# A change to a kernel

A Trainium2 kernel in raw Bass. Each change is traced through the code before it is run; then its result is given, and at the end why.

## The inputs

From the reference program:

~~~python
D_MODEL = 1024
BATCH = 1
SEQ = 512
DEPTH = 1
DA_HEADS = 8
DA_DH = 64
DA_QK = DA_HEADS * 2 * DA_DH
DA_V = DA_HEADS * 2 * DA_DH
DA_QBLOCK = 128
ROPE_THETA = 10000.0
GDN_HEADS = 8
GDN_DK = 128
GDN_DV = 128
GDN_QK = GDN_HEADS * GDN_DK
GDN_VW = GDN_HEADS * GDN_DV
GDN_CONV_DIM = 2 * GDN_QK + GDN_VW
CONV_K = 5
GDN_CHUNK = 64
N_EXPERTS = 16
EXPERT_FF = 2048
CAP_FACTOR = 2
NORM_EPS = 1e-6
IN_WIDTH = 2 * DA_QK + DA_V + GDN_CONV_DIM + GDN_VW + 4 * GDN_HEADS + 2 * D_MODEL
CHUNK = 64
BAND_PREV = 8
BAND = (BAND_PREV + 1) * CHUNK
REL_CLIP = 256
N_REL = REL_CLIP + CHUNK
W_A = D_MODEL // 2
HEAD_A = 64
H_A = W_A // HEAD_A
W_B = D_MODEL // 2
HEAD_B = 64
H_B = W_B // HEAD_B
DECAY_LORA = 64
A_LORA = 64
GATE_LORA = 128
D_FF = 4 * D_MODEL
ATT_COLS = 3 * W_A
RWKV_COLS = 3 * W_B + DECAY_LORA + A_LORA + GATE_LORA
GATE_COLS = 2 * D_MODEL
IN_COLS = ATT_COLS + RWKV_COLS + GATE_COLS
RMS_EPS = 1e-6
GN_EPS = HEAD_B * 1e-5
NEG_INF = -1e30
def setup_inputs(seed=0):
    out = dict(first_inputs(seed))
    for name, value in second_inputs(seed + 1).items():
        if name != "x":
            out[name + "_2"] = value
    return out
def setup_inputs(seed=0):
    import zlib
    import numpy as np
    out = dict(_drawn_inputs(seed))
    spreads = {}
    factors = {'gdn_norm_w': 3.597,
     'lambda_q1': 3.628,
     'lambda_k1': 8.0,
     'subln_w': 2.994,
     'norm2_w': 2.814,
     'lambda_k2': 2.856}
    for name, (base, spread) in spreads.items():
        noise = np.random.default_rng([zlib.crc32(name.encode()), seed]).standard_normal(out[name].shape)
        drawn = base * np.exp(spread * noise) if base else spread * noise
        out[name] = __import__('jax').numpy.asarray(drawn.astype(out[name].dtype))
    for name, factor in factors.items():
        out[name] = (out[name] * factor).astype(out[name].dtype)
    return out
~~~

## The kernel

This version passes the check below. Parts that the changes do not touch are left out, as marked.

~~~python
import math
from contextlib import ExitStack
import numpy as np
import concourse.bass as bass
from concourse import mybir
F32 = mybir.dt.float32
F32R = mybir.dt.float32r
ALU = mybir.AluOpType
ACT = mybir.ActivationFunctionType
AX = mybir.AxisListType
P = 128
T = 512
TC = T // P
D = 1024
DC = D // P
EPS = 1e-6
AH = 8
GH = 8
# ... lines 19 to 23 left out
C_Q, C_K, C_V = 0, 1024, 2048
# ... lines 25 to 29 left out
WA = 512
# ... lines 31 to 99 left out
CHAINS = (
# ... lines 101 to 107 left out
    "w_loaded1 256, w2_loaded1 352",
    "w_loaded2 256, w2_loaded2 336",
# ... lines 110 to 117 stand in the diff
    "n1_tp 8, n2_tp 8, n3_tp 8, n4_tp 8",
    "qk_proj 16, iv_c32_0 16, ro_logits 1, up_proj 32",
    "qk_rot 16, ab_turned 1, ro_turned 2, dn_proj 16",
    "v_proj 16, iv_c16_0 2, mo_gathered 16",
    "ab_proj 1, b_qk 8, iv_c32_2 16",
    "ab_cum 1, iv_rows0 16, mo_hturned 32, b_v 8, iv_c16_2 2",
# ... lines 124 to 142 left out
    "mg_proj 32, m2_proj 32",
    "out_proj 16, o2_proj 16",
    "n1_sq 4, n2_sq 4, n3_sq 4, n4_sq 4",
    "n1_ln 1, n2_ln 1, n3_ln 1, n4_ln 1",
# ... lines 147 to 155 stand in the diff
    "at_pt 32, iv_c16_1 2, mo_y 32, pn1_r 1",
    "an_sq 4, iv_rows1 16, mo_selt 16, pn1_sq 4",
# ... lines 158 to 215 left out
    "sc_state0 6, u_masked 32",
    "sc_state1 6, s_state 6",
    "sc_t0 6, s_scaled 6",
    "sc_r0 6, s_y 8",
    "sc_t1 6, s_faded 4",
    "sc_r1 6, g_step 8",
# ... lines 222 to 234 stand in the diff
    _words = _chain.replace(",", "").split()
    _sum = 0
# ... lines 237 to 243 left out
M_X = (M_SMALL + 1830) // 8 * 8
M_HT = M_X + TC * D
M_RING = M_HT + DC * T
SLOT = DC * 256
SLOTS = 3
M_HI = M_RING + 2 * SLOT
M_DYN = M_HI + 2 * SLOT
M_END = M_DYN + 29696
def build_program(nc, a):
    ctx = ExitStack()
    with ctx:
        sbuf_at = (nc.sbuf_base + 127) // 128 * 128
        S = nc.alloc_sbuf_tensor_at("S", [P, M_END], F32, offset=sbuf_at)
        PS = ctx.enter_context(nc.psum_tensor("PS", [P, 8, 512], F32))
        sems = {}
        def sem(name):
            first = CHAIN_OF.get(name, (name, 0))[0]
            if first not in sems:
                sems[first] = ctx.enter_context(nc.semaphore(first))
            return sems[first]
        def count(name, value):
            return sem(name), value + CHAIN_OF.get(name, (name, 0))[1]
        def at(off, *shape):
            n = 1
            for s in shape:
                n *= s
            v = S[:, off:off + n]
            if len(shape) == 2:
                v = v.rearrange("p (a b) -> p a b", a=shape[0])
            elif len(shape) == 3:
                v = v.rearrange("p (a b c) -> p a b c", a=shape[0], b=shape[1])
            return v
# ... lines 276 to 300 left out
        X = at(M_X, TC, D)
        HT = at(M_HT, DC, T)
        WH = [at(M_HI + s * SLOT, DC, 256) for s in range(2)]
# ... lines 304 to 330 left out
        GCT = diag[:, 0, :]
        gct_dram = nc.dram_tensor("decay_rows", (2 * TC * 8, P), F32, kind="Internal").ap()
# ... lines 333 to 338 stand in the diff
        htl_dram = nc.dram_tensor("low_parts", (P, DC * T), F32, kind="Internal").ap()
        def load(name, src, done, value):
            where[name] = len(loads)
            loads.append((src, done, value))
# ... lines 343 to 349 stand in the diff
                load(("g", gr, j), cols(a["w_in"], c), "gp_proj", 12 * gr + 2 * (j + 1))
        for j in range(4):
            load(("z", j), cols(a["w_in"], C_Z + 256 * j), "z_proj", 2 * (j + 1))
        for k in range(4):
            for m, (w, c) in enumerate(((a["w_proj_attn"], 0), (a["w_proj_gdn"], 0),
# ... lines 355 to 369 stand in the diff
            g, o = divmod(v.offset - M_HT, SLOT)
            if g not in r_blocks:
                r_blocks[g] = nc.alloc_sbuf_tensor_at(f"r_block{g}", [P, SLOT], F32R, offset=sbuf_at + 4 * (M_HT + g * SLOT))
            return bass.AP(r_blocks[g][:, 0:1].tensor, o, [[SLOT, P]] + [list(d) for d in v.ap[1:]])
        def rounded(v):
            return r32(v).bitcast(F32)
        def after(name):
            k = turn_of[name] + 1
            if k < len(splits) and splits[k][0] == name[0] and (name[0] != "g" or splits[k][1] == name[1]):
                return splits[k]
            return None
        def half_at(o, s):
            return at(o + s * SLOT, SLOT)
        def split_act(act, name):
            if name is None:
                return
            k = turn_of[name]
            await_slot(act, name)
            if k >= 2:
                _, done, value = loads[where[splits[k - 2]]]
                act.wait_ge(*count(done, value))
            act.activation(r32(WH[k % 2]), slot_of(name), ACT.Copy).then_inc(sem("w_high"), 1)
        def split_pool(pool, name):
            if name is None:
                return
            k = turn_of[name]
            pool.wait_ge(*count("w_high", k + 1))
            w = slot_of(name)
            pool.tensor_tensor(r32(w), w, rounded(WH[k % 2]), ALU.subtract).then_inc(sem("w_low"), 1)
# ... lines 399 to 405 stand in the diff
                    if tag in ("n3", "n4"):
                        act.wait_ge(*count(s, v - TC + tc + 1))
                    elif tc == 0:
                        act.wait_ge(*count(s, v))
                act.activation(HT[:, 2 * tc:2 * tc + 2, :], grid(X[:, tc, :], 2), ACT.Square,
                               accum_out=ss[:, tc:tc + 1]).then_inc(sem(tag + "_sq"), 1)
            act.wait_ge(*count(tag + "_sq", TC))
            act.activation(lnv, ss, ACT.Ln, bias=eps, scale=1.0 / D).then_inc(sem(tag + "_ln"), 1)
            act.wait_ge(*count(tag + "_ln", 1))
            act.activation(rs, lnv, ACT.Exp, scale=-0.5).then_inc(sem(tag + "_r"), 1)
            for dc in range(DC):
                act.wait_ge(*count(tag + "_tp", dc + 1))
                out = HT[:, dc, :] if tag == "n2" else r32(HT[:, dc, :])
                act.activation(out, PS[:, dc % 2, :], ACT.Copy, scale=vec(weight, dc)).then_inc(sem(tag + "_ht"), 1)
# ... lines 420 to 424 left out
        def norm_low_dve(dve, tag, low, weight):
            for dc in range(DC):
                dve.wait_ge(*count(tag + "_ht", dc + 1))
                dve.scalar_tensor_tensor(r32(low[:, dc, :]), PS[:, dc % 2, :], vec(weight, dc), rounded(HT[:, dc, :]),
                                         ALU.mult, ALU.subtract).then_inc(sem(tag + "_lo"), 1)
        def norm_pe(pe, tag):
            pe.wait_ge(*count(tag + "_dg", TC))
            for dc in range(DC):
                if dc >= 2:
                    pe.wait_ge(*count(tag + ("_ht" if tag == "n2" else "_lo"), dc - 1))
# ... lines 435 to 442 left out
        def split_tile(pe, out, w, off, low):
            high_w, low_w = w
            for dc in range(DC):
                wh, wl = (r32(v[:, dc, off:off + P]) for v in (high_w, low_w))
                pe.matmul(out, wh, r32(HT[:, dc, :]), start=(dc == 0), stop=False)
# ... lines 448 to 466 stand in the diff
        V = at(M_DYN + 8192, TC, D)
        OA = at(M_DYN + 12288, TC, D)
        A0 = M_DYN + 20480
# ... lines 470 to 486 left out
        def attention_pe(pe):
            pe.wait_ge(*count("n1_lo", DC))
            def rotate(p):
                pe.wait_ge(*count("qk_raw", p + 1))
                if p >= 2:
                    pe.wait_ge(*count("qk_sin", p - 1))
                pe.matmul(PS[:, 2 + p % 2, :], const("rot"), qk_raw[:, p % 2, :], start=True, stop=True)\
                    .then_inc(sem("qk_rot"), 1)
            for p in range(16):
                if p % 2 == 0:
                    await_split(pe, ("qk", p // 2))
                if p >= 2:
                    pe.wait_ge(*count("qk_raw", p - 1))
                split_tile(pe, PS[:, p % 2, :], parts_of(("qk", p // 2)), P * (p % 2), HTL)\
                    .then_inc(sem("qk_proj"), 1)
# ... lines 502 to 517 stand in the diff
                    for dc in range(DC):
                        mm = pe.matmul(PS[:, 4, tc * 32:(tc + 1) * 32], rounded(src[:, dc, tc * P:(tc + 1) * P]), wab[:, dc, :],
# ... lines 520 to 527 left out
            def scores(i):
                h, qc, b = i // TC, i % TC, 2 * (i % 2)
                if i == 0:
                    pe.wait_ge(*count("qk_done", 16))
                    pe.wait_ge(*count("qk_sin", 16))
# ... lines 533 to 582 left out
        def attention_act(act):
            for p in range(16):
                if p % 2 == 0:
                    split_act(act, after(("qk", p // 2)) or ("v", 0))
                act.wait_ge(*count("qk_proj", p + 1))
                if p >= 2:
# ... lines 589 to 601 stand in the diff
            act.activation(nexp_a, row("a_log"), ACT.Exp).then_inc(sem("ab_exp"), 1)
            act.activation(tmp16b, tmp16, ACT.Exp, scale=-1.0).then_inc(sem("ab_exp"), 1)
            act.wait_ge(*count("ab_exp", 2))
            act.activation(tmp16b, tmp16b, ACT.Ln, bias=1.0).then_inc(sem("ab_ln"), 1)
            act.activation(BETA, ab[:, :, 16:32], ACT.Tanh, scale=0.5).then_inc(sem("ab_ln"), 1)
# ... lines 607 to 619 left out
            def copy_turned(i):
# ... lines 621 to 623 left out
                act.activation(pT[:, i % 2, :], PS[:, 4 + i % 2, :], ACT.Copy).then_inc(sem("at_pt"), 1)
            for s in range(A_STEPS + 2):
                if s < A_STEPS:
                    exps(s)
                if s == 1:
                    act.wait_ge(*count("ab_turned", 1))
                    act.activation(GCT[0:64, :], PS[0:64, 4, 192:320], ACT.Copy).then_inc(sem("ab_rows"), 1)
# ... lines 631 to 633 left out
            for tc in range(TC):
                act.activation(at(M_DYN + 4096 + 1024 * tc, D), OA[:, tc, :], ACT.Square).then_inc(sem("an_sq"), 1)
# ... lines 636 to 657 left out
                    .then_inc(sem("qk_sin"), 1)
# ... lines 659 to 1295 left out
        def gate_act(act):
            for d in range(2):
                act.wait_ge(*count(f"sc_second{d}", 4))
            for h in range(GH):
# ... lines 1300 to 1308 left out
                if h >= 2:
                    act.wait_ge(*count("zn_norm", h - 1))
                act.activation(ZR[:, h % 2, :], ZL[:, h % 2, :], ACT.Exp, scale=-0.5).then_inc(sem("zn_r"), 1)
            for h in range(GH):
# ... lines 1313 to 1315 left out
                if h >= 2:
                    act.wait_ge(*count("z_silu", h - 1))
                act.activation(ZT[:, h % 2, :], PS[:, h % 2, :], ACT.Tanh, scale=0.5).then_inc(sem("z_tanh"), 1)
        def gate_dve(dve):
            for h in range(GH):
                dve.wait_ge(*count("zn_r", h + 1))
                dve.tensor_tensor(OG[:, h, :], OG[:, h, :], ZR[:, h % 2, :], ALU.mult).then_inc(sem("zn_norm"), 1)
            for h in range(GH):
                dve.wait_ge(*count("z_tanh", h + 1))
                dve.scalar_tensor_tensor(ZS[:, h % 2, :], ZT[:, h % 2, :], 1.0, PS[:, h % 2, :], ALU.add, ALU.mult)\
                    .then_inc(sem("z_silu"), 1)
                dve.wait_ge(*count("z_silu", h + 1))
                dve.wait_ge(*count("zn_norm", h + 1))
                dve.scalar_tensor_tensor(OG[:, h, :], ZS[:, h % 2, :], gdn_half, OG[:, h, :], ALU.mult, ALU.mult)\
                    .then_inc(sem("z_og"), 1)
# ... lines 1331 to 1337 stand in the diff
                    (await_slot if m < 2 else await_split)(pe, ("m", k, m))
                    if k == 0 and m == 0:
                        pe.wait_ge(*count("ot_back", 16))
                        pe.wait_ge(*count("z_og", GH))
                        pe.wait_ge(*count("z_silu", GH))
                    if k:
                        pe.wait_ge(*count("mg_done", 4 * (k - 1) + (2, 4, 2, 4)[m]))
                    for j in range(2):
                        out = PS[:, 2 * m + j, :]
                        if m < 2:
                            mm = feature_tile(pe, out, slot_of(("m", k, m)), P * j, (OT2, OG)[m])
# ... lines 1349 to 1363 stand in the diff
                    split_act(act, ("m", k, 2))
                split_act(act, ("m", k, 3))
                for m in (2, 3):
                    for j in range(2):
                        act.wait_ge(*count("mg_proj", 8 * k + 2 * m + j + 1))
                        if k:
# ... lines 1370 to 1375 stand in the diff
                    for j in range(2):
# ... lines 1377 to 1396 stand in the diff
                group_pe(pe, gr)
                heads_pe(pe, gr)
# ... lines 1399 to 1437 left out
        def gate_pool(pool):
            low_parts_back(pool, 1)
            for j in range(4):
                split_pool(pool, ("z", j))
# ... lines 1442 to 1453 stand in the diff
        YE = at(E0 + 3072, D)
        SEL = at(E0 + 4096, TC, P)
# ... lines 1456 to 1491 left out
        def moe_load(eng, i, k):
            kind, e, q = chunk_kind(k)
            o = moe_ring[k % MSLOTS]
            if kind == "down":
                src, dst = wd_v[i, e, :, 4 * q:4 * q + 4, :], at(o, 4, D)
            else:
                g, kh = q
                src = (wg_v if kind == "gate" else wu_v)[i, e, :, 4 * kh:4 * kh + 4, 1024 * g:1024 * g + 1024]
                dst = at(o, 4, D)
            if not isinstance(i, int):
                src = src.rearrange("a p x n -> (a p) x n")
            eng.dma_start(dst, src).then_inc(sem(f"mo_in{k % MSLOTS}"), 16)
# ... lines 1504 to 1515 left out
        def moe_sp(sp):
            sp.wait_ge(*count("z_og", GH))
            sp.wait_ge(*count("ext_out", 16))
            sp.dma_start(w_r, a["w_router"][0].rearrange("(dc p) n -> p dc n", p=P)).then_inc(sem("router_in"), 16)
# ... lines 1520 to 1526 stand in the diff
            for tc in range(TC):
                for dc in range(DC):
                    mm = pe.matmul(PS[:, 2, tc * NE:(tc + 1) * NE], HT[:, dc, tc * P:(tc + 1) * P], w_r[:, dc, :],
# ... lines 1530 to 1535 left out
            pe.wait_ge(*count("ro_slot", 1))
            for tc in range(TC):
# ... lines 1538 to 1544 stand in the diff
            norm_dve(dve, "n2")
            dve.wait_ge(*count("ro_logits", 1))
            lg = grid(PS[:, 2, 0:TC * NE], TC)
            dve.tensor_reduce(rmax, lg, AX.X, ALU.max).then_inc(sem("ro_max"), 1)
            dve.wait_ge(*count("ro_max", 1))
            dve.tensor_tensor(LOG, lg, spread(rmax, NE), ALU.subtract).then_inc(sem("ro_shift"), 1)
            dve.wait_ge(*count("ro_exp", 1))
            dve.tensor_reduce(rsum, AFF, AX.X, ALU.add).then_inc(sem("ro_sum"), 1)
# ... lines 1553 to 1556 left out
            for tc in range(TC):
                dve.tensor_copy(ACCX[:, tc, :], X[:, tc, :]).then_inc(sem("mo_start"), 1)
# ... lines 1559 to 1647 left out
        def experts_act(act):
            with act.Fori(0, PAIRS) as i:
                act.wait_ge(*count("mo_used", i * 24))
                for dc in range(DC):
                    act.wait_ge(*count("mo_gathered", i * 2 + (dc // 4 + 1)))
                    act.activation(XE[:, dc, :], PS[:, dc // 4, (dc % 4) * P:(dc % 4 + 1) * P], ACT.Copy,
                                   scale=vec("norm2", dc)).then_inc(sem("mo_x"), 1)
# ... lines 1655 to 1665 left out
                            .then_inc(sem("mo_he"), 1)
# ... lines 1667 to 1711 left out
        def final1_act(act):
# ... lines 1713 to 1717 left out
            act.activation(lnv, ss, ACT.Ln, bias=eps, scale=1.0 / D).then_inc(sem("f1_ln"), 1)
            act.wait_ge(*count("f1_ln", 1))
            act.activation(rs, lnv, ACT.Exp, scale=-0.5).then_inc(sem("f1_r"), 1)
# ... lines 1721 to 1726 left out
        B2 = M_DYN
        loads2 = []
        where2 = {}
        def load2(name, src, dst_shape, done, value):
            where2[name] = len(loads2)
            loads2.append((src, dst_shape, done, value))
        def cols2(w, c, n=256):
            return w[0, :, c:c + n].rearrange("(dc p) n -> p dc n", p=P)
        full, part, rows2 = (DC, 256), (4, 256), (2, D)
# ... lines 1736 to 1742 stand in the diff
            for m, (w, c, shape) in enumerate(((a["proj_a_2"], 0, part), (a["proj_b_2"], 0, part),
# ... lines 1744 to 1750 stand in the diff
            load2(("d", j), a["w_down_2"][0, 256 * j:256 * (j + 1), :].rearrange("(f p) n -> p f n", p=P), rows2,
                  "dn_proj", j + 1)
        def slot2(name):
            n = where2[name]
            third = B2 + (16384 if n < where2[("m", 0, 0)] else 22528)
            return at(third if n % SLOTS == 2 else M_RING + (n % SLOTS) * SLOT, *loads2[n][1])
        LOW3 = at(B2 + 22528, DC, T)
# ... lines 1758 to 1764 stand in the diff
            return splits2[k] if k < len(splits2) else None
        def split2_act(act, name):
            k = turn2[name]
            await2(act, name)
            if k >= 2:
                _, _, done, value = loads2[where2[splits2[k - 2]]]
                act.wait_ge(*count(done, value))
            act.activation(r32(WH[k % 2]), slot2(name), ACT.Copy).then_inc(sem("w2_high"), 1)
        def splits2_pool(pool, kinds):
            for name in splits2:
                if name[0] in kinds:
                    k, w = turn2[name], slot2(name)
                    pool.wait_ge(*count("w2_high", k + 1))
                    pool.tensor_tensor(r32(w), w, rounded(WH[k % 2]), ALU.subtract).then_inc(sem("w2_low"), 1)
# ... lines 1779 to 1785 stand in the diff
        x2_dram = nc.dram_tensor("x_between", (P, TC * D), F32, kind="Internal").ap()
        toe_dram = nc.dram_tensor("bias_rows", (H2, TOE), F32, kind="Internal").ap()
        EXT = at(M_DYN + 28704, TOE)
        REV = at(M_DYN + 28704 + TOE, N_REL)
# ... lines 1790 to 1797 left out
        V2 = at(B2 + 4096, TC, WA)
# ... lines 1799 to 1807 left out
        YAT = at(M_X + 2048, 4, T)
# ... lines 1809 to 1822 left out
        def band_pe(pe):
            pe.wait_ge(*count("n3_lo", DC))
            for p in range(8):
                if p % 2 == 0:
                    await_split2(pe, ("qk", p // 2))
# ... lines 1828 to 1843 stand in the diff
                if i >= 2:
# ... lines 1845 to 1879 left out
        def band_act(act):
            for p in range(8):
                if p % 2 == 0:
                    split2_act(act, after2(("qk", p // 2)))
# ... lines 1884 to 1895 stand in the diff
                    act.wait_ge(*count("b_negmax", s + 1))
# ... lines 1897 to 1899 left out
                if s >= 2:
# ... lines 1901 to 1905 left out
                    act.activation(PT2[:, i % 2, 0:n], PS[:, 2 + i % 2, 0:n], ACT.Copy).then_inc(sem("b_pt"), 1)
            act.wait_ge(*count("x2_kept", 16))
            for m in range(4):
                act.wait_ge(*count("b_ya_turned", m + 1))
                act.activation(YAT[:, m, :], PS[:, m % 2, :], ACT.Copy).then_inc(sem("b_yat"), 1)
# ... lines 1911 to 2110 left out
        HH_ = small(2, 64)
        HT_ = small(2, 64)
# ... lines 2113 to 2228 left out
        def state_dve(dve, hf):
            def col(t, c):
                return spread(t[:, 2 * hf:2 * hf + 2, c], 64)
            for c in range(TC):
                k = TC * hf + c
                if c < TC - 1:
# ... lines 2235 to 2237 left out
                    dst = HH_ if c == 0 else HT_
# ... lines 2239 to 2257 left out
        YBT = at(B2 + 19456, 4, T)
# ... lines 2259 to 2274 left out
        def rout_act(act):
# ... lines 2276 to 2278 left out
            act.activation(gl_, gv, ACT.Ln, bias=s_gneps, scale=1.0 / 64).then_inc(sem("g_ln"), 1)
            act.wait_ge(*count("g_ln", 1))
            act.activation(gv, gl_, ACT.Exp, scale=-0.5).then_inc(sem("g_ln"), 1)
            for m in range(4):
                act.wait_ge(*count("g_turned", m + 1))
                act.activation(YBT[:, m, :], PS[:, m % 2, :], ACT.Copy).then_inc(sem("g_ybt"), 1)
        def rout_dve(dve):
# ... lines 2286 to 2288 left out
            dve.memset(s_gneps, GN_EPS).then_inc(sem("g_step"), 1)
            dve.wait_ge(*count("s_y", 2 * TC))
            dve.tensor_reduce(gm, Y32, AX.X, ALU.add).then_inc(sem("g_step"), 1)
            dve.wait_ge(*count("g_step", 2))
            dve.tensor_scalar(gm, gm, 1.0 / 64, None, ALU.mult).then_inc(sem("g_step"), 1)
            dve.wait_ge(*count("g_step", 3))
            dve.tensor_tensor(Y32, Y32, spread(gm, 64), ALU.subtract).then_inc(sem("g_cent"), 1)
            dve.wait_ge(*count("g_sq", 1))
            dve.tensor_reduce(gv, Q32, AX.X, ALU.add).then_inc(sem("g_var"), 1)
            dve.wait_ge(*count("g_ln", 2))
            dve.wait_ge(*count("g_cent", 1))
            dve.tensor_tensor(Y32, Y32, spread(gv, 64), ALU.mult).then_inc(sem("g_step"), 1)
            dve.wait_ge(*count("ln_in", 16))
            dve.wait_ge(*count("g_step", 4))
            dve.tensor_tensor(YTOK, YTOK, every(LNR[:, 0, :], TC), ALU.mult).then_inc(sem("g_step"), 1)
            dve.wait_ge(*count("g_var", 1))
            dve.tensor_tensor(Q32, VT.rearrange("p t (h i) -> p (t h) i", h=H2),
                              spread(bon.rearrange("p t h -> p (t h)"), 64), ALU.mult).then_inc(sem("g_step"), 1)
            dve.wait_ge(*count("g_step", 6))
            dve.tensor_tensor(YTOK, YTOK, every(LNR[:, 1, :], TC), ALU.add).then_inc(sem("g_step"), 1)
            dve.wait_ge(*count("g_step", 7))
            dve.tensor_tensor(YTOK, YTOK, YSQ, ALU.add).then_inc(sem("g_step"), 1)
            dve.wait_ge(*count("g_step", 8))
            dve.wait_ge(*count("g_gate", 1))
# ... lines 2313 to 2318 stand in the diff
            for k in range(4):
                for m in range(4):
                    (await2 if m < 2 else await_split2)(pe, ("m", k, m))
                    if m == 2 and k == 0:
                        pe.wait_ge(*count("low2_back", 32))
                    if k:
                        pe.wait_ge(*count("m2_done", 4 * (k - 1) + (2, 4, 2, 4)[m]))
                    for j in range(2):
                        out = PS[:, 2 * m + j, :]
                        if m < 2:
                            w, src = slot2(("m", k, m)), (YAT, YBT)[m]
                            for dc in range(4):
                                mm = pe.matmul(out, w[:, dc, P * j:P * j + P], src[:, dc, :],
                                               start=(dc == 0), stop=(dc == 3))
# ... lines 2333 to 2347 stand in the diff
                    split2_act(act, ("m", k, m))
                for m in (2, 3):
                    for j in range(2):
                        act.wait_ge(*count("m2_proj", 8 * k + 2 * m + j + 1))
                        if k:
                            act.wait_ge(*count("m2_done", 4 * (k - 1) + 2 * (m - 2) + j + 1))
# ... lines 2354 to 2379 stand in the diff
        def post_norm_act(act, tag, ready, U):
            for s, v in ready:
                act.wait_ge(*count(s, v))
            for tc in range(TC):
                if tc:
                    act.wait_ge(*count(tag + "_sq", tc))
                act.activation(SQJ, U[:, tc, :], ACT.Square, accum_out=ss[:, tc:tc + 1]).then_inc(sem(tag + "_sq"), 1)
            act.wait_ge(*count(tag + "_sq", TC))
            act.activation(lnv, ss, ACT.Ln, bias=eps, scale=1.0 / D).then_inc(sem(tag + "_ln"), 1)
            act.wait_ge(*count(tag + "_ln", 1))
            act.activation(rs, lnv, ACT.Exp, scale=-0.5).then_inc(sem(tag + "_r"), 1)
# ... lines 2391 to 2404 left out
        def ffn_pe(pe):
            pe.wait_ge(*count("pn1_x", TC))
            norm_pe(pe, "n4")
            pe.wait_ge(*count("n4_lo", DC))
            for t in range(D_FF // P):
                if t % 2 == 0:
                    await_split2(pe, ("u", t // 2))
# ... lines 2412 to 2415 left out
            for f in range(D_FF // P):
# ... lines 2417 to 2420 left out
                for n in range(8):
                    tc, half = n // 2, n % 2
# ... lines 2423 to 2446 left out
                dve.tensor_tensor(U1[:, t, :], RL[:, t % 2, :], RL[:, t % 2, :], ALU.mult).then_inc(sem("up_sq"), 1)
# ... lines 2448 to 2491 left out
        def block2_pool(pool):
# ... lines 2493 to 2496 left out
            pool.wait_ge(*count("s_y", 2 * TC))
            pool.wait_ge(*count("g_gate", 1))
# ... lines 2499 to 2505 stand in the diff
            for n, (src, shape, done, value) in enumerate(loads2):
                if n == 0:
# ... lines 2508 to 2531 left out
                if n == where2[("d", 0)]:
                    sp.wait_ge(*count("pn1_x", TC))
                    sp.dma_start(ROWF, a["rows"][2].unsqueeze(0).to_broadcast([P, D])).then_inc(sem("rowf_in"), 16)
                if n >= SLOTS:
                    sp.wait_ge(*count(loads2[n - SLOTS][2], loads2[n - SLOTS][3]))
                sp.dma_start(slot2(list(where2)[n]), src).then_inc(sem(f"w2_loaded{n % SLOTS}"), 16)
# ... lines 2538 to 2669 left out
~~~

## The check

Each version is built for the chip and then run in the instruction-level simulator with its race detector on. The run must end, and the outputs must be finite and agree with the reference within bounds. A version can fail by a data race, a semaphore race, a deadlock, NaN or inf, wrong values, a read of memory that it has not written, or a refusal by the build. The simulator fills memory that was never written with NaN and refuses most reads of bytes that still belong to an earlier tile.

## Change 1, to the kernel above

~~~diff
--- before.py
+++ after.py
@@ -110,8 +110,8 @@
     "n1_lo 8, n3_lo 8, n4_lo 8",
     "low_out 32, low2_out 32",
     "low_back 64, low2_back 32",
-    "w_high 36, w2_high 37",
-    "w_low 36, w2_low 37",
+    "w_high 40, w2_high 41",
+    "w_low 40, w2_low 41",
     "gct_out 32, ot_out 16, x2_kept 16",
     "ot_back 16, x2_back 32",
     "x_back 16, stored 64",
@@ -147,9 +147,9 @@
     "n1_r 1, n2_r 1, n3_r 1, n4_r 1",
     "n1_ht 8, n2_ht 8, n3_ht 8, n4_ht 8",
     "qk_raw 16, ab_rows 1, ro_exp 1, m2_tanh 16",
-    "v_done 16, iv_asm0 20, mo_x 64, o2_copied 16",
+    "v_done 8, iv_asm0 20, mo_x 64, o2_copied 8",
     "lam_exp 1, iv_diag0 12, b_qk_done 8, iv_low2 10, pn2_ln 1",
-    "ab_exp 2, iv_lt0 2, mo_he 32, b_v_done 8, iv_asm2 20, pn2_r 1",
+    "ab_exp 2, iv_lt0 2, mo_he 32, b_v_done 4, iv_asm2 20, pn2_r 1",
     "ab_ln 2, iv_zero0 4, b_exp 32, iv_diag2 12",
     "ab_decays 3, iv_pt0 8, b_pt 32, iv_lt2 2",
     "at_exp 64, iv_c32_1 16, mo_tanh 32, pn1_ln 1",
@@ -222,13 +222,13 @@
     "sc_faded0 4, t_bon 1",
     "sc_faded1 4, s_grown 6",
     "sc_second0 4, g_yb 1",
-    "sc_second1 4, m2_done 16",
-    "zn_norm 8, m2_sum 8",
+    "sc_second1 4, m2_done 16, m2_lo 8",
+    "zn_norm 8, m2_sum 8, m2_hi 8",
     "z_silu 8, pn1_u 4",
     "z_og 8, pn1_x 4",
-    "mg_done 16, up_sq 32",
-    "mg_sum 8, pn2_u 4",
-    "x1_done 16, pn2_x 4",
+    "mg_done 16, mg_lo 8, up_sq 32",
+    "mg_sum 8, mg_hi 8, pn2_u 4",
+    "x1_done 8, pn2_x 4",
 )
 CHAIN_OF = {}
 for _chain in CHAINS:
@@ -333,6 +333,8 @@
         ot_dram = nc.dram_tensor("attention_out", (P, 8 * T), F32, kind="Internal").ap()
         def cols(w, c):
             return w[0, :, c:c + 256].rearrange("(dc p) n -> p dc n", p=P)
+        def wide(w, c, kh, half):
+            return w[0, 512 * kh:512 * kh + 512, c + 512 * half:c + 512 * half + 512].rearrange("(dc p) n -> p dc n", p=P)
         loads = []
         where = {}
         HTL = at(M_DYN + 16384, DC, T)
@@ -343,7 +345,7 @@
         for j in range(8):
             load(("qk", j), cols(a["w_in"], C_Q + 256 * j), "qk_proj", 2 * (j + 1))
         for j in range(4):
-            load(("v", j), cols(a["w_in"], C_V + 256 * j), "v_proj", 4 * (j + 1))
+            load(("v", j), wide(a["w_in"], C_V, j % 2, j // 2), "v_proj", 4 * (j + 1))
         for gr in range(2):
             for j in range(6):
                 c = C_G + 1024 * (j // 2) + gr * 512 + 256 * (j % 2)
@@ -355,15 +357,15 @@
                                         (a["w_in"], C_GATE_A), (a["w_in"], C_GATE_G))):
                 load(("m", k, m), cols(w, c + 256 * k), "mg_proj", 8 * k + 2 * (m + 1))
         for j in range(4):
-            load(("o", j), cols(a["w_out"], 256 * j), "out_proj", 4 * (j + 1))
+            load(("o", j), wide(a["w_out"], 0, j % 2, j // 2), "out_proj", 4 * (j + 1))
         def slot_of(name):
             n = where[name]
             third = M_DYN + (12288 if n < where[("m", 0, 0)] else 26624)
-            return at(third if n % SLOTS == 2 else M_RING + (n % SLOTS) * SLOT, DC, 256)
+            return at(third if n % SLOTS == 2 else M_RING + (n % SLOTS) * SLOT, *((4, T) if name[0] in ("v", "o") else (DC, 256)))
         def await_slot(eng, name):
             n = where[name]
             eng.wait_ge(*count(f"w_loaded{n % SLOTS}", 16 * (n // SLOTS + 1)))
-        splits = [n for n in where if n[0] in ("qk", "v", "g", "z") or (n[0] == "m" and n[2] >= 2)]
+        splits = [n for n in where if n[0] in ("qk", "v", "g", "z", "o") or (n[0] == "m" and n[2] >= 2)]
         turn_of = {n: k for k, n in enumerate(splits)}
         r_blocks = {}
         def r32(v):
@@ -399,7 +401,8 @@
         def await_split(pe, name):
             pe.wait_ge(*count("w_low", turn_of[name] + 1))
         def parts_of(name):
-            return WH[turn_of[name] % 2], slot_of(name)
+            high = at(M_HI + turn_of[name] % 2 * SLOT, 4, T) if name[0] in ("v", "o") else WH[turn_of[name] % 2]
+            return high, slot_of(name)
         def norm_act(act, tag, ready, weight):
             for tc in range(TC):
                 for s, v in ready:
@@ -448,19 +451,14 @@
                 pe.matmul(out, wh, r32(low[:, dc, :]), start=False, stop=False)
                 mm = pe.matmul(out, wl, r32(HT[:, dc, :]), start=False, stop=(dc == DC - 1))
             return mm
-        def split_token_tile(pe, out, w, low, tc):
+        def wide_token_tile(pe, out, w, high, low, kh, tc):
             high_w, low_w = w
             s = slice(tc * P, (tc + 1) * P)
-            for dc in range(DC):
-                hi = r32(HT[:, dc, s])
-                pe.matmul(out, hi, r32(high_w[:, dc, :]), start=(dc == 0), stop=False)
+            for dc in range(4):
+                hi = r32(high[:, 4 * kh + dc, s])
+                pe.matmul(out, hi, r32(high_w[:, dc, :]), start=(kh == 0 and dc == 0), stop=False)
                 pe.matmul(out, hi, r32(low_w[:, dc, :]), start=False, stop=False)
-                mm = pe.matmul(out, r32(low[:, dc, s]), r32(high_w[:, dc, :]), start=False, stop=(dc == DC - 1))
-            return mm
-        def token_tile(pe, out, w, src, tc):
-            for dc in range(DC):
-                mm = pe.matmul(out, src[:, dc, tc * P:(tc + 1) * P], w[:, dc, :],
-                               start=(dc == 0), stop=(dc == DC - 1))
+                mm = pe.matmul(out, r32(low[:, 4 * kh + dc, s]), r32(high_w[:, dc, :]), start=False, stop=(kh == 1 and dc == 3))
             return mm
         QT = at(M_DYN, 8, T)
         KT = at(M_DYN + 4096, 8, T)
@@ -502,16 +500,15 @@
                 if p:
                     rotate(p - 1)
             rotate(15)
-            for p in range(16):
-                j, tc = p // 4, p % 4
-                if tc == 0:
-                    await_split(pe, ("v", j))
-                if p < 2:
+            for j in range(4):
+                half, kh = divmod(j, 2)
+                await_split(pe, ("v", j))
+                if j == 2:
                     pe.wait_ge(*count("qk_raw", 16))
-                else:
-                    pe.wait_ge(*count("v_done", p - 1))
-                split_token_tile(pe, PS[:, p % 2, 0:256], parts_of(("v", j)), HTL, tc).then_inc(sem("v_proj"), 1)
-            pe.wait_ge(*count("v_done", 16))
+                    pe.wait_ge(*count("qk_sin", 16))
+                for tc in range(TC):
+                    wide_token_tile(pe, PS[:, 4 - 4 * half + tc, :], parts_of(("v", j)), HT, HTL, kh, tc).then_inc(sem("v_proj"), 1)
+            pe.wait_ge(*count("v_done", 8))
             pe.wait_ge(*count("wab_in", 16))
             for tc in range(TC):
                 for n, src in enumerate((HT, HTL)):
@@ -589,13 +586,14 @@
                     act.wait_ge(*count("qk_rot", p - 1))
                     act.wait_ge(*count("qk_cos", p - 1))
                 act.activation(qk_raw[:, p % 2, :], PS[:, p % 2, :], ACT.Copy).then_inc(sem("qk_raw"), 1)
-            for p in range(16):
-                j, tc = p // 4, p % 4
-                if tc == 0:
-                    split_act(act, after(("v", j)))
-                act.wait_ge(*count("v_proj", p + 1))
-                act.activation(V[:, tc, 256 * j:256 * (j + 1)], PS[:, p % 2, 0:256], ACT.Copy)\
-                    .then_inc(sem("v_done"), 1)
+            for j in range(4):
+                half, kh = divmod(j, 2)
+                split_act(act, after(("v", j)))
+                for tc in range(TC):
+                    if kh:
+                        act.wait_ge(*count("v_proj", 8 * half + 4 + tc + 1))
+                        act.activation(V[:, tc, 512 * half:512 * half + 512], PS[:, 4 - 4 * half + tc, :], ACT.Copy)\
+                            .then_inc(sem("v_done"), 1)
             act.wait_ge(*count("lam_sum", 1))
             act.activation(lam_e, lam_e, ACT.Exp).then_inc(sem("lam_exp"), 1)
             act.wait_ge(*count("ab_abs", 1))
@@ -1331,7 +1329,16 @@
         OT2 = at(M_DYN, AH, T)
         MT = at(M_DYN + 4096, DC, T)
         MG_T = at(M_DYN + 8192, 4, T)
-        MG_N = at(M_DYN + 10240, 2, T)
+        MG_N = at(M_DYN + 22528, 2, T)
+        MTL = [at(M_DYN + (20480 if k < 4 else 8192) + T * k, T) for k in range(DC)]
+        def out_tile(pe, out, w, kh, tc):
+            s = slice(tc * P, (tc + 1) * P)
+            for dc in range(4):
+                hi = r32(MT[:, 4 * kh + dc, s])
+                pe.matmul(out, hi, r32(w[0][:, dc, :]), start=(kh == 0 and dc == 0), stop=False)
+                pe.matmul(out, hi, r32(w[1][:, dc, :]), start=False, stop=False)
+                mm = pe.matmul(out, r32(MTL[4 * kh + dc][:, s]), r32(w[0][:, dc, :]), start=False, stop=(kh == 1 and dc == 3))
+            return mm
         def merge_pe(pe):
             for k in range(4):
                 for m in range(4):
@@ -1349,15 +1356,13 @@
                         else:
                             mm = split_tile(pe, out, parts_of(("m", k, m)), P * j, HTL)
                         mm.then_inc(sem("mg_proj"), 1)
-            pe.wait_ge(*count("mg_sum", DC))
+            pe.wait_ge(*count("mg_lo", DC))
             pe.wait_ge(*count("mg_done", 16))
-            for p in range(16):
-                j, tc = p // 4, p % 4
-                if tc == 0:
-                    await_slot(pe, ("o", j))
-                if p >= 8:
-                    pe.wait_ge(*count("x1_done", p - 7))
-                token_tile(pe, PS[:, p % 8, 0:256], slot_of(("o", j)), MT, tc).then_inc(sem("out_proj"), 1)
+            for j in range(4):
+                half, kh = divmod(j, 2)
+                await_split(pe, ("o", j))
+                for tc in range(TC):
+                    out_tile(pe, PS[:, 4 * half + tc, :], parts_of(("o", j)), kh, tc).then_inc(sem("out_proj"), 1)
         def merge_act(act):
             for k in range(4):
                 if k:
@@ -1370,6 +1375,8 @@
                             act.wait_ge(*count("mg_done", 4 * (k - 1) + 2 * (m - 2) + j + 1))
                         act.activation(MG_T[:, 2 * (m - 2) + j, :], PS[:, 2 * m + j, :], ACT.Tanh, scale=0.5)\
                             .then_inc(sem("mg_tanh"), 1)
+            for j in range(4):
+                split_act(act, ("o", j))
         def merge_dve(dve):
             for k in range(4):
                 for m in range(2):
@@ -1377,20 +1384,23 @@
                         dve.wait_ge(*count("mg_tanh", 4 * k + 2 * m + j + 1))
                         dst = MT[:, 2 * k + j, :] if m == 0 else MG_N[:, j, :]
                         if m and k:
-                            dve.wait_ge(*count("mg_sum", 2 * k - 1 + j))
+                            dve.wait_ge(*count("mg_lo", 2 * k - 1 + j))
                         dve.scalar_tensor_tensor(dst, MG_T[:, 2 * m + j, :], 1.0, PS[:, 2 * m + j, :], ALU.add, ALU.mult)\
                             .then_inc(sem("mg_done"), 1)
                 for j in range(2):
                     dve.wait_ge(*count("mg_done", 4 * k + 3 + j))
-                    dve.tensor_tensor(MT[:, 2 * k + j, :], MT[:, 2 * k + j, :], MG_N[:, j, :], ALU.add)\
-                        .then_inc(sem("mg_sum"), 1)
+                    n = 2 * k + j
+                    dve.tensor_tensor(MG_N[:, j, :], MT[:, n, :], MG_N[:, j, :], ALU.add).then_inc(sem("mg_sum"), 1)
+                    dve.wait_ge(*count("mg_sum", n + 1))
+                    dve.tensor_copy(r32(MT[:, n, :]), MG_N[:, j, :]).then_inc(sem("mg_hi"), 1)
+                    dve.wait_ge(*count("mg_hi", n + 1))
+                    dve.tensor_tensor(r32(MTL[n]), MG_N[:, j, :], rounded(MT[:, n, :]), ALU.subtract).then_inc(sem("mg_lo"), 1)
             dve.wait_ge(*count("x_back", 16))
-            for p in range(16):
-                j, tc = p // 4, p % 4
-                dve.wait_ge(*count("out_proj", p + 1))
-                xs = X[:, tc, 256 * j:256 * (j + 1)]
-                dve.scalar_tensor_tensor(xs, PS[:, p % 8, 0:256], 0.5, xs, ALU.mult, ALU.add)\
-                    .then_inc(sem("x1_done"), 1)
+            for half in range(2):
+                for tc in range(TC):
+                    dve.wait_ge(*count("out_proj", 8 * half + 4 + tc + 1))
+                    xs = X[:, tc, 512 * half:512 * half + 512]
+                    dve.scalar_tensor_tensor(xs, PS[:, 4 * half + tc, :], 0.5, xs, ALU.mult, ALU.add).then_inc(sem("x1_done"), 1)
         def GDN_PE(pe):
             pe.wait_ge(*count("an_ot", AH))
             for gr in range(2):
@@ -1442,12 +1452,14 @@
             for k in range(4):
                 for m in (2, 3):
                     split_pool(pool, ("m", k, m))
+            for j in range(4):
+                split_pool(pool, ("o", j))
         M_MOE = M_RING
         MSLOT = DC * 512
         MSLOTS = 6
         moe_ring = [M_MOE + s * MSLOT for s in (5, 2, 1, 4, 0, 3)]
-        FREE = ((("z_og", GH), ("z_silu", GH)), (("mg_proj", 26),), (("mg_proj", 32),),
-                (("mg_done", 16), ("mg_sum", DC)), (("out_proj", 12),), (("out_proj", 16),))
+        FREE = ((("z_og", GH), ("z_silu", GH)), (("mg_proj", 26),), (("out_proj", 16),),
+                (("out_proj", 16),), (("out_proj", 12),), (("out_proj", 16),))
         E0 = M_MOE + MSLOTS * MSLOT
         XE = at(E0, DC, P)
         HE = [at(E0 + 1024 + 1024 * e, FF // P, CAP) for e in range(2)]
@@ -1520,7 +1532,7 @@
             sp.dma_start(NORMF, a["rows"][0].unsqueeze(0).to_broadcast([P, D])).then_inc(sem("router_in"), 16)
             moe_loads(sp)
         def router_pe(pe):
-            pe.wait_ge(*count("x1_done", 16))
+            pe.wait_ge(*count("x1_done", 8))
             norm_pe(pe, "n2")
             pe.wait_ge(*count("n2_ht", DC))
             pe.wait_ge(*count("router_in", 32))
@@ -1538,7 +1550,7 @@
                 mm = pe.transpose(PS[:, 3, tc * NE:(tc + 1) * NE], CUM[0:NE, tc * P:(tc + 1) * P], ident[0:NE, 0:NE])
             mm.then_inc(sem("ro_turned"), 1)
         def router_act(act):
-            norm_act(act, "n2", [("x1_done", 16)], "norm2")
+            norm_act(act, "n2", [("x1_done", 8)], "norm2")
             act.wait_ge(*count("ro_shift", 1))
             act.activation(AFF, LOG, ACT.Exp).then_inc(sem("ro_exp"), 1)
         def router_dve(dve):
@@ -1736,7 +1748,7 @@
         for j in range(4):
             load2(("qk", j), cols2(a["w_in_2"], 256 * j), full, "b_qk", 2 * (j + 1))
         for j in range(2):
-            load2(("v", j), cols2(a["w_in_2"], 2 * WA + 256 * j), full, "b_v", TC * (j + 1))
+            load2(("v", j), wide(a["w_in_2"], 2 * WA, j, 0), (4, T), "b_v", TC * (j + 1))
         for j in range(7):
             load2(("r", j), cols2(a["w_in_2"], B2_R + 256 * j), full, "r_proj", 2 * (j + 1))
         for k in range(4):
@@ -1744,7 +1756,7 @@
                                                (a["w_in_2"], B2_GATE, full), (a["w_in_2"], B2_GATE + D, full))):
                 load2(("m", k, m), cols2(w, c + 256 * k), shape, "m2_proj", 8 * k + 2 * (m + 1))
         for j in range(4):
-            load2(("o", j), cols2(a["w_out_2"], 256 * j), full, "o2_proj", 4 * (j + 1))
+            load2(("o", j), wide(a["w_out_2"], 0, j % 2, j // 2), (4, T), "o2_proj", 4 * (j + 1))
         for j in range(16):
             load2(("u", j), cols2(a["w_up_2"], 256 * j), full, "up_proj", 2 * (j + 1))
         for j in range(16):
@@ -1758,7 +1770,7 @@
         LOW3G = at(B2 + 24576, DC, T)
         LOW4 = at(B2 + 16384, DC, T)
         low2_dram = nc.dram_tensor("low_parts_2", (P, DC * T), F32, kind="Internal").ap()
-        splits2 = [n for n in where2 if n[0] in ("qk", "v", "r", "u") or (n[0] == "m" and n[2] >= 2)]
+        splits2 = [n for n in where2 if n[0] in ("qk", "v", "r", "u", "o") or (n[0] == "m" and n[2] >= 2)]
         turn2 = {n: k for k, n in enumerate(splits2)}
         def after2(name):
             k = turn2[name] + 1
@@ -1779,7 +1791,8 @@
         def await_split2(pe, name):
             pe.wait_ge(*count("w2_low", turn2[name] + 1))
         def parts2(name):
-            return WH[turn2[name] % 2], slot2(name)
+            high = at(M_HI + turn2[name] % 2 * SLOT, 4, T) if name[0] in ("v", "o") else WH[turn2[name] % 2]
+            return high, slot2(name)
         def await2(eng, name):
             n = where2[name]
             eng.wait_ge(*count(f"w2_loaded{n % SLOTS}", 16 * (n // SLOTS + 1)))
@@ -1828,16 +1841,12 @@
                 if p >= 2:
                     pe.wait_ge(*count("b_qk_done", p - 1))
                 split_tile(pe, PS[:, p % 2, :], parts2(("qk", p // 2)), P * (p % 2), LOW3).then_inc(sem("b_qk"), 1)
-            for p in range(8):
-                j, tc = p // 4, p % 4
-                if tc == 0:
-                    await_split2(pe, ("v", j))
-                if p < 2:
-                    pe.wait_ge(*count("b_qk_done", 8))
-                else:
-                    pe.wait_ge(*count("b_v_done", p - 1))
-                split_token_tile(pe, PS[:, p % 2, 0:256], parts2(("v", j)), LOW3, tc).then_inc(sem("b_v"), 1)
-            pe.wait_ge(*count("b_v_done", 8))
+            for kh in range(2):
+                await_split2(pe, ("v", kh))
+                for tc in range(TC):
+                    wide_token_tile(pe, PS[:, 4 + tc, :], parts2(("v", kh)), HT, LOW3, kh, tc).then_inc(sem("b_v"), 1)
+            pe.wait_ge(*count("b_v_done", 4))
+            pe.wait_ge(*count("b_qk_done", 8))
             def scores(i):
                 h, tc = divmod(i, TC)
                 s, n = slice(64 * (h % 2), 64 * (h % 2) + 64), P * (tc + 1)
@@ -1884,12 +1893,11 @@
                 act.wait_ge(*count("b_qk", p + 1))
                 dst = (QT2 if p < 4 else KT2)[:, p % 4, :]
                 act.activation(dst, PS[:, p % 2, :], ACT.Copy).then_inc(sem("b_qk_done"), 1)
-            for p in range(8):
-                j, tc = p // 4, p % 4
-                if tc == 0:
-                    split2_act(act, after2(("v", j)))
-                act.wait_ge(*count("b_v", p + 1))
-                act.activation(V2[:, tc, 256 * j:256 * (j + 1)], PS[:, p % 2, 0:256], ACT.Copy).then_inc(sem("b_v_done"), 1)
+            for j in range(2):
+                split2_act(act, after2(("v", j)))
+            for tc in range(TC):
+                act.wait_ge(*count("b_v", TC + tc + 1))
+                act.activation(V2[:, tc, :], PS[:, 4 + tc, :], ACT.Copy).then_inc(sem("b_v_done"), 1)
             for s in range(UNITS2 + 2):
                 if s < UNITS2:
                     h, tc = divmod(s, TC)
@@ -2313,6 +2321,15 @@
             dve.tensor_tensor(YTOK, YTOK, PS[:, 4:8, :], ALU.mult).then_inc(sem("g_yb"), 1)
         UT = at(B2 + 15360, TC, D)
         ROWM = at(B2 + 25600, D)
+        MTL2 = [at(B2 + (12288 + T * k if k < 4 else T * (k - 4)), T) for k in range(DC)]
+        def out2_tile(pe, out, w, kh, tc):
+            s = slice(tc * P, (tc + 1) * P)
+            for dc in range(4):
+                hi = r32(MT[:, 4 * kh + dc, s])
+                pe.matmul(out, hi, r32(w[0][:, dc, :]), start=(kh == 0 and dc == 0), stop=False)
+                pe.matmul(out, hi, r32(w[1][:, dc, :]), start=False, stop=False)
+                mm = pe.matmul(out, r32(MTL2[4 * kh + dc][:, s]), r32(w[0][:, dc, :]), start=False, stop=(kh == 1 and dc == 3))
+            return mm
         def merge2_pe(pe):
             pe.wait_ge(*count("g_yb", 1))
             pe.wait_ge(*count("g_ybt", 4))
@@ -2333,15 +2350,13 @@
                         else:
                             mm = split_tile(pe, out, parts2(("m", k, m)), P * j, LOW3G)
                         mm.then_inc(sem("m2_proj"), 1)
-            pe.wait_ge(*count("m2_sum", DC))
+            pe.wait_ge(*count("m2_lo", DC))
             pe.wait_ge(*count("m2_done", 16))
-            for p in range(16):
-                j, tc = p // 4, p % 4
-                if tc == 0:
-                    await2(pe, ("o", j))
-                if p >= 8:
-                    pe.wait_ge(*count("o2_copied", p - 7))
-                token_tile(pe, PS[:, p % 8, 0:256], slot2(("o", j)), MT, tc).then_inc(sem("o2_proj"), 1)
+            for j in range(4):
+                half, kh = divmod(j, 2)
+                await_split2(pe, ("o", j))
+                for tc in range(TC):
+                    out2_tile(pe, PS[:, 4 * half + tc, :], parts2(("o", j)), kh, tc).then_inc(sem("o2_proj"), 1)
         def merge2_act(act):
             for k in range(4):
                 for m in (2, 3):
@@ -2354,26 +2369,33 @@
                         g = 8 * (m - 2) + 2 * k + j
                         act.activation(MG_T[:, 2 * (m - 2) + j, :], PS[:, 2 * m + j, :], ACT.Tanh, scale=0.5,
                                        bias=s_gbh[:, g:g + 1]).then_inc(sem("m2_tanh"), 1)
-            for p in range(16):
-                j, tc = p // 4, p % 4
-                act.wait_ge(*count("o2_proj", p + 1))
-                act.activation(UT[:, tc, 256 * j:256 * j + 256], PS[:, p % 8, 0:256], ACT.Copy, scale=0.5)\
-                    .then_inc(sem("o2_copied"), 1)
-            post_norm_act(act, "pn1", [("o2_copied", 16)], UT)
+            for j in range(4):
+                split2_act(act, ("o", j))
+            for half in range(2):
+                for tc in range(TC):
+                    act.wait_ge(*count("o2_proj", 8 * half + 4 + tc + 1))
+                    act.activation(UT[:, tc, 512 * half:512 * half + 512], PS[:, 4 * half + tc, :], ACT.Copy, scale=0.5)\
+                        .then_inc(sem("o2_copied"), 1)
+            post_norm_act(act, "pn1", [("o2_copied", 8)], UT)
+        MG_N2 = at(B2 + 10240, 2, T)
         def merge2_dve(dve):
             for k in range(4):
                 for m in range(2):
                     for j in range(2):
                         dve.wait_ge(*count("m2_tanh", 4 * k + 2 * m + j + 1))
-                        dst = MT[:, 2 * k + j, :] if m == 0 else MG_N[:, j, :]
+                        dst = MT[:, 2 * k + j, :] if m == 0 else MG_N2[:, j, :]
                         if m and k:
-                            dve.wait_ge(*count("m2_sum", 2 * k - 1 + j))
+                            dve.wait_ge(*count("m2_lo", 2 * k - 1 + j))
                         dve.scalar_tensor_tensor(dst, MG_T[:, 2 * m + j, :], 1.0, PS[:, 2 * m + j, :], ALU.add, ALU.mult)\
                             .then_inc(sem("m2_done"), 1)
                 for j in range(2):
                     dve.wait_ge(*count("m2_done", 4 * k + 3 + j))
-                    dve.tensor_tensor(MT[:, 2 * k + j, :], MT[:, 2 * k + j, :], MG_N[:, j, :], ALU.add)\
-                        .then_inc(sem("m2_sum"), 1)
+                    n = 2 * k + j
+                    dve.tensor_tensor(MG_N2[:, j, :], MT[:, n, :], MG_N2[:, j, :], ALU.add).then_inc(sem("m2_sum"), 1)
+                    dve.wait_ge(*count("m2_sum", n + 1))
+                    dve.tensor_copy(r32(MT[:, n, :]), MG_N2[:, j, :]).then_inc(sem("m2_hi"), 1)
+                    dve.wait_ge(*count("m2_hi", n + 1))
+                    dve.tensor_tensor(r32(MTL2[n]), MG_N2[:, j, :], rounded(MT[:, n, :]), ALU.subtract).then_inc(sem("m2_lo"), 1)
             dve.wait_ge(*count("x2_back", 32))
             post_norm_dve(dve, "pn1", UT, ROWM)
         SQJ = at(B2 + 24576, D)
@@ -2499,7 +2521,7 @@
             for s in range(2):
                 pool.dma_start(r32(half_at(B2 + 24576, s)), low2_dram[:, s * SLOT:(s + 1) * SLOT])\
                     .then_inc(sem("low2_back"), 16)
-            splits2_pool(pool, ("m", "u"))
+            splits2_pool(pool, ("m", "o", "u"))
         def block2_sp(sp):
             sp.wait_ge(*count("mo_used", 24 * PAIRS))
             last_scatter = ("mo_scattered", 8 * PAIRS)
~~~

### Trace

1. Hunks in order.
 - `CHAINS`: `w_high`/`w_low` 36→40, `w2_*` 37→41; `v_done`, `o2_copied`, `x1_done` 16→8; `b_v_done` 8→4; new links `mg_lo`, `mg_hi`, `m2_lo`, `m2_hi`.
 - `wide`: a source of 512 rows by 512 columns. `v` and `o` loads, `slot_of` and `parts_of` take shape (4, 512); `o` joins `splits`.
 - `wide_token_tile` replaces `split_token_tile` and `token_tile`.
 - V projection: banks 4-7, then 0-3; evacuation in 8 copies.
 - Merge 1: `MG_N` moves to M_DYN+22528, `MTL` is new, `out_tile` uses banks 0-7, and the DVE makes sum, high part and low part.
 - Pool splits `o`; `FREE` and router counts change.
 - Block 2: the same for `v`, `o`, `MTL2`, `MG_N2`, `merge2_*`, and `splits2_pool`.

2. Split totals. `splits` has 8 qk + 4 v + 12 g + 4 z + 8 m = 36, plus 4 o = 40. `splits2` has 4 + 2 + 7 + 8 + 16 = 37, plus 4 = 41. Both agree with the chain.

3. V projection, block 1. Does j=0 write banks still being read? Projection and rotation used banks 0-3; j=0 writes `PS[:, 4 - 0 + tc, :]`, banks 4-7. At j=2 banks 0-3 are taken after `qk_raw` 16 and `qk_sin` 16. Each bank gets `start` at kh=0, dc=0 and `stop` at kh=1, dc=3, one group per bank of 512 fp32. ACT waits `v_proj` 8*half+5+tc: 5 first, 16 last. Eight copies give `v_done` 8, which PE awaits before touching bank 4. The order is closed.

4. WH reuse for v. Split k waits the done value of k-2; v0 is done at `v_proj` 4, its last tile. The value 4(j+1) fits four tiles per load.

5. Band V. Banks 4-7, tiles 1-4 for kh=0 and 5-8 for kh=1; ACT waits `TC + tc + 1` = 5..8 and gives `b_v_done` 4. The removed per-tile wait on `b_qk_done` is covered by the added `pe.wait_ge(*count("b_qk_done", 8))` before scores.

6. Shapes in the split. `split_act` writes `r32(WH[k % 2])`, (8, 256), from `slot_of(name)`, now (4, 512); `split_pool` mixes them too. Element counts are both 2048 and both views are contiguous, so flat order agrees. The Trainium skill does not say whether the builder insists on equal shapes, so this stays a risk, not a finding.

7. `o` loads. Block 1 has 28 loads before m and 16 of m, so o0..o3 are n=44..47 in slots 2, 0, 1, 2. o3 waits o0, `out_proj` 4. o2's split waits `out_proj` 4 as well. No cycle arises if `mg_lo` is reached.

8. `FREE`. MoE ring offset 4 is M_DYN+8192..12288, holding `MG_T` and `MTL[4..7]` (10240..12288); it now waits `out_proj` 16. WH (offset 1) also waits 16, since o3 uses it. Ring offset 0 waits 12, after o2 in slot 1. These close. Where `OG`, `w_r` and `NORMF` lie is left out, so overlap with 20480..23552 cannot be settled.

9. Merge DVE, semaphores. What number does each name stand for? `sem(name)` returns `sems[first]`, one semaphore per chain, and `count` gives `value + CHAIN_OF[name][1]`. The lines filling `CHAIN_OF` are partly left out, but `_sum = 0` over the words makes the second entry the total of the links before. That works only where a link finishes before the next begins.

10. The new chain is `"mg_sum 8, mg_hi 8, pn2_u 4"`: base 0 for `mg_sum`, base 8 for `mg_hi`. First trip, k=0, j=0, n=0:
 - `mg_done` 3 is met, and the sum increments the semaphore to 1.
 - `dve.wait_ge(*count("mg_sum", 1))` asks for 1 and passes.
 - `tensor_copy(...).then_inc(sem("mg_hi"), 1)` raises the same semaphore to 2.
 - `dve.wait_ge(*count("mg_hi", 1))` asks for 8 + 1 = 9.

11. Can anything else raise it from 2 to 9? The other `mg_sum` and `mg_hi` increments, n=1..7, stand behind this wait in the same DVE program. `pn2_u` belongs to the end of block 2. So 9 is never reached and the DVE stops at n=0.

12. Who hangs with it? PE at k=1, m=0 needs `mg_done` 2, which has arrived, but k=1, m=1 needs 4; the DVE gave 4 before the sum, so PE proceeds through k=1. At k=2, m=0, it needs `mg_done` 6, which the DVE never supplies. `mg_lo` 8 never arrives, so output projection, router and block 2 never run.

13. The `mg_done 16, mg_lo 8` chain has the same fault. At k=1, m=1, j=0 the wait `mg_lo` 1 asks for 17; even without step 11 the semaphore would hold 6 + 2 = 8. Block 2 repeats it: `zn_norm 8, m2_sum 8, m2_hi 8` makes the first `m2_hi` wait 17 against 10, and `m2_lo` waits from base 20 against interleaved `m2_done`.

14. Is a semaphore race met earlier? At the stop only the DVE has incremented the `mg_sum` chain, in its own program with a wait after the sum, and the `mg_lo` increment has not been issued. So the unmet wait comes before any mixing of `mg_done` with `mg_lo`.

15. Weighing. The interleaved links on shared semaphores leave a wait for 9 at value 2 on every schedule. The shape difference of step 6 could refuse the build sooner, but no printed line demands it. The forecast is a deadlock in merge 1.

Verdict before the run: it deadlocks (chance of passing: 3 in 100).

### Result

The version deadlocked.

~~~text
DeadlockException: Deadlock detected!
simulate(): machine quiescent with 58 timeline(s) still parked — deadlock:
  core 0 I-10210: parked on SemWait { wait: SyncWait { sync_type: semaphore, id: 105, ant_name: Some("w_loaded0"), wait_mode: sem_ge_imm, wait_value: Some(224), wait_reg: None }, receive_overhead_ns: 4 }
  core 0 I-12833: parked on SemWait { wait: SyncWait { sync_type: semaphore, id: 239, ant_name: Some("mg_sum"), wait_mode: sem_ge_imm, wait_value: Some(9), wait_reg: None }, receive_overhead_ns: 7 }
  core 0 I-14333: parked on SemWait { wait: SyncWait { sync_type: semaphore, id: 221, ant_name: Some("w_high"), wait_mode: sem_ge_imm, wait_value: Some(34), wait_reg: None }, receive_overhead_ns: 35 }
[cut]
~~~

## Trying a fix

Steps 9 to 11 found this fault: the parked `mg_sum` wait for 9 is `count("mg_hi", 1)`, base 8. Step 13 names its siblings `mg_lo`, `m2_hi`, `m2_lo`. The repair numbers each trio on one link, three counts per feature tile, without adding semaphores.

~~~diff
--- before.py
+++ after.py
@@ -223,10 +223,10 @@
     "sc_faded1 4, s_grown 6",
     "sc_second0 4, g_yb 1",
-    "sc_second1 4, m2_done 16, m2_lo 8",
-    "zn_norm 8, m2_sum 8, m2_hi 8",
+    "sc_second1 4, m2_done 16",
+    "zn_norm 8, m2_sum 24",
     "z_silu 8, pn1_u 4",
     "z_og 8, pn1_x 4",
-    "mg_done 16, mg_lo 8, up_sq 32",
-    "mg_sum 8, mg_hi 8, pn2_u 4",
+    "mg_done 16, up_sq 32",
+    "mg_sum 24, pn2_u 4",
     "x1_done 8, pn2_x 4",
 )
@@ -1357,5 +1357,5 @@
                             mm = split_tile(pe, out, parts_of(("m", k, m)), P * j, HTL)
                         mm.then_inc(sem("mg_proj"), 1)
-            pe.wait_ge(*count("mg_lo", DC))
+            pe.wait_ge(*count("mg_sum", 3 * DC))
             pe.wait_ge(*count("mg_done", 16))
             for j in range(4):
@@ -1385,5 +1385,5 @@
                         dst = MT[:, 2 * k + j, :] if m == 0 else MG_N[:, j, :]
                         if m and k:
-                            dve.wait_ge(*count("mg_lo", 2 * k - 1 + j))
+                            dve.wait_ge(*count("mg_sum", 3 * (2 * k - 1 + j)))
                         dve.scalar_tensor_tensor(dst, MG_T[:, 2 * m + j, :], 1.0, PS[:, 2 * m + j, :], ALU.add, ALU.mult)\
                             .then_inc(sem("mg_done"), 1)
@@ -1392,8 +1392,8 @@
                     n = 2 * k + j
                     dve.tensor_tensor(MG_N[:, j, :], MT[:, n, :], MG_N[:, j, :], ALU.add).then_inc(sem("mg_sum"), 1)
-                    dve.wait_ge(*count("mg_sum", n + 1))
-                    dve.tensor_copy(r32(MT[:, n, :]), MG_N[:, j, :]).then_inc(sem("mg_hi"), 1)
-                    dve.wait_ge(*count("mg_hi", n + 1))
-                    dve.tensor_tensor(r32(MTL[n]), MG_N[:, j, :], rounded(MT[:, n, :]), ALU.subtract).then_inc(sem("mg_lo"), 1)
+                    dve.wait_ge(*count("mg_sum", 3 * n + 1))
+                    dve.tensor_copy(r32(MT[:, n, :]), MG_N[:, j, :]).then_inc(sem("mg_sum"), 1)
+                    dve.wait_ge(*count("mg_sum", 3 * n + 2))
+                    dve.tensor_tensor(r32(MTL[n]), MG_N[:, j, :], rounded(MT[:, n, :]), ALU.subtract).then_inc(sem("mg_sum"), 1)
             dve.wait_ge(*count("x_back", 16))
             for half in range(2):
@@ -2351,5 +2351,5 @@
                             mm = split_tile(pe, out, parts2(("m", k, m)), P * j, LOW3G)
                         mm.then_inc(sem("m2_proj"), 1)
-            pe.wait_ge(*count("m2_lo", DC))
+            pe.wait_ge(*count("m2_sum", 3 * DC))
             pe.wait_ge(*count("m2_done", 16))
             for j in range(4):
@@ -2386,5 +2386,5 @@
                         dst = MT[:, 2 * k + j, :] if m == 0 else MG_N2[:, j, :]
                         if m and k:
-                            dve.wait_ge(*count("m2_lo", 2 * k - 1 + j))
+                            dve.wait_ge(*count("m2_sum", 3 * (2 * k - 1 + j)))
                         dve.scalar_tensor_tensor(dst, MG_T[:, 2 * m + j, :], 1.0, PS[:, 2 * m + j, :], ALU.add, ALU.mult)\
                             .then_inc(sem("m2_done"), 1)
@@ -2393,8 +2393,8 @@
                     n = 2 * k + j
                     dve.tensor_tensor(MG_N2[:, j, :], MT[:, n, :], MG_N2[:, j, :], ALU.add).then_inc(sem("m2_sum"), 1)
-                    dve.wait_ge(*count("m2_sum", n + 1))
-                    dve.tensor_copy(r32(MT[:, n, :]), MG_N2[:, j, :]).then_inc(sem("m2_hi"), 1)
-                    dve.wait_ge(*count("m2_hi", n + 1))
-                    dve.tensor_tensor(r32(MTL2[n]), MG_N2[:, j, :], rounded(MT[:, n, :]), ALU.subtract).then_inc(sem("m2_lo"), 1)
+                    dve.wait_ge(*count("m2_sum", 3 * n + 1))
+                    dve.tensor_copy(r32(MT[:, n, :]), MG_N2[:, j, :]).then_inc(sem("m2_sum"), 1)
+                    dve.wait_ge(*count("m2_sum", 3 * n + 2))
+                    dve.tensor_tensor(r32(MTL2[n]), MG_N2[:, j, :], rounded(MT[:, n, :]), ALU.subtract).then_inc(sem("m2_sum"), 1)
             dve.wait_ge(*count("x2_back", 32))
             post_norm_dve(dve, "pn1", UT, ROWM)
~~~

For tile n the sum, high part and low part now bring the link to 3n+1, 3n+2 and 3n+3, all from the DVE in program order, and PE waits for 24. The `mg_done` and `m2_done` chains hold one running link again. A left-out wait on `mg_sum` or `m2_sum` for 8 would now pass early. The unprinted homes of `OG`, `w_r` and `NORMF` may also hide an overlap with `MTL` or `MG_N`. A pass is more likely than not. Chance of passing: 68 in 100.

The patched version passed the check.

The run confirms that the chains were the whole fault: the build, the race detector and the values pass, though the patched version was not run on a chip. The patch cures the fault. Each wait still names the same step of the DVE's program, so no overlap or part of the change is lost, only the separate names. Leaving the four new names out of `CHAINS` would also give each its own count, at the cost of four more semaphores; whether that many are free is not printed, and it was not tried. The block 2 hunks were not tested alone.

## Why change 1 failed

The rule comes from the code. All names in one `CHAINS` entry share one semaphore, and `count` adds the sizes of the earlier links, so each link must finish before the next one starts. Before the change, `mg_sum` and `mg_done` each ran alone during the merge, and the links behind them belong to the end of block 2. A chip would hang too: the increments that the wait needs come after it in program order, and the Trainium skill's page on debugging hangs lists unsatisfiable semaphore waits as a cause.

The trace in hindsight. The forecast of a deadlock in merge 1 was right. Steps 10 and 11 decided it, and both hold.

Step 12's stall at k=2 matches the parked waits: load 39, `("m", 2, 3)`, needs slot 0 freed by `mg_proj` 18, so ACT's wait for `w_loaded0` 224 and Pool's wait for `w_high` 34 stay unmet. Step 13's further faults were not reached in the run, and the patched version has none of them.

Step 6's doubt is settled: the build accepted the mixed (8, 256) and (4, 512) views, which the patched version keeps. Step 8's open overlap rested on left-out lines; the patched version keeps those addresses and draws no objection from the simulator. Step 9 inferred the base from partly hidden code, and the message bears it out.

To carry over. When a new counter is appended to a chain of counters that share one semaphore with summed bases, check that every increment of the earlier links can arrive without any wait on the new link having passed. Check also that each increment of the new link is ordered after the earlier links' increments or after the waits on them, since otherwise such a wait can pass early. Counters that advance in turn within one loop must not be separate links of one chain; where one engine makes them all in order, they can be one link with a combined count.
